# A change to a kernel

A Trainium2 kernel in Tile. Each change is traced through the code before it is run; then its result is given, and at the end why.

## The inputs

From the reference program:

~~~python
D_MODEL = 1024
BATCH = 1
SEQ = 128
DEPTH = 1
DEC_BATCH = 1
DEC_SEQ = 512
PAST_LEN = 128
GRID_W = 64
HEAD_DIM = 64
RW_HEADS = 8
RW_WIDTH = RW_HEADS * HEAD_DIM
NA_HEADS = 8
NA_WIDTH = NA_HEADS * HEAD_DIM
LORA_DECAY = 64
LORA_ICLR = 64
LORA_GATE = 128
NA_ROWS = 8
NA_COLS = 16
NA_QCOLS = 16
NA_KCOLS = 32
Q_BLOCK = 128
FF_HIDDEN = -(-8 * D_MODEL // (3 * 256)) * 256
RW_COLS = 3 * RW_WIDTH + 2 * LORA_DECAY + 2 * LORA_ICLR + LORA_GATE
NA_IN_COLS = 3 * NA_WIDTH
IN_COLS = RW_COLS + NA_IN_COLS + 2 * D_MODEL
RW_SPLITS = (RW_WIDTH, 2 * RW_WIDTH, 3 * RW_WIDTH,
             3 * RW_WIDTH + 2 * LORA_DECAY,
             3 * RW_WIDTH + 2 * LORA_DECAY + 2 * LORA_ICLR)
IN_SPLITS = (RW_COLS, RW_COLS + NA_IN_COLS, RW_COLS + NA_IN_COLS + D_MODEL)
RMS_EPS = 1e-6
GN_EPS = 64e-5
L2_EPS = 1e-12
NEG_INF = -1e30
kernel_name = "hybrid_rwkv7_natten_prefix_step"
~~~

The reference program's inputs, by name, type and shape:

~~~text
x_prompt: float32 [1, 128, 1024]
x_sample: float32 [1, 512, 1024]
state_rwkv: float32 [1, 1, 2, 8, 64, 64]
cache_na_k: float32 [1, 1, 128, 8, 64]
cache_na_v: float32 [1, 1, 128, 8, 64]
c: float32 [1, 1024]
c_ctx: float32 [1024]
norm1_g: float32 [1, 1024]
norm2_g: float32 [1, 1024]
w_ada: float32 [1, 1024, 6144]
b_ada: float32 [1, 6144]
w_in: float32 [1, 1024, 5504]
shift_mu: float32 [1, 2, 1920]
rw_w0: float32 [1, 2, 512]
rw_w_up: float32 [1, 2, 64, 512]
rw_a0: float32 [1, 2, 512]
rw_a_up: float32 [1, 2, 64, 512]
rw_g_up: float32 [1, 128, 512]
rw_k_k: float32 [1, 512]
rw_k_a: float32 [1, 512]
rw_r_k: float32 [1, 8, 64]
rw_ln_g: float32 [1, 512]
rw_ln_b: float32 [1, 512]
na_q_g: float32 [1, 64]
na_k_g: float32 [1, 64]
na_rpb: float32 [1, 8, 15, 31]
w_o_rwkv: float32 [1, 512, 1024]
w_o_na: float32 [1, 512, 1024]
w_out: float32 [1, 1024, 1024]
ffn_w1: float32 [1, 1024, 2816]
ffn_w3: float32 [1, 1024, 2816]
ffn_w2: float32 [1, 2816, 1024]
~~~

## The kernel

This version passes the check below. Parts that the changes do not touch are left out, as marked.

~~~python
from contextlib import ExitStack
import concourse.bass as bass
import concourse.tile as tile
from concourse import mybir
from concourse._compat import with_exitstack
F32 = mybir.dt.float32
F32R = mybir.dt.float32r
AF = mybir.ActivationFunctionType
ALU = mybir.AluOpType
PSUM = bass.MemoryType.PSUM
DRAM = bass.MemoryType.DRAM
P = 128
NT = 640
NS = 512
H2 = 320
DEC_C = 0.6065306597126334
# ... lines 17 to 27 stand in the diff
for _n, _w in (("mu0", 15), ("mu1", 15), ("w0", 8), ("a0", 8), ("kk", 4), ("ka", 4), ("rk", 4),
               ("lg", 4), ("lb", 4), ("qg", 1), ("kg", 1), ("n1", 8), ("n2", 8), ("bada", 48),
               ("c", 16)):
    CO[_n] = _o
# ... lines 32 to 35 left out
for _n, _w in (("ident", 128), ("blkj", 128), ("blk1", 128), ("strict", 64), ("incl", 64),
               ("blk2", 2), ("sel", 2), ("scan", 640), ("nam", 96)):
    KO[_n] = _o
    _o += _w
NCONST = _o
def V(ap, dims, off=0):
# ... lines 42 to 48 stand in the diff
    def open_pool(stack, name, bufs=1, space=None):
# ... lines 50 to 58 stand in the diff
        cn[0] += 1
        return f"{s}_{cn[0]}"
    K = cp.tile([P, NCONST], F32, name="K")
    C = cp.tile([P, NCOL], F32, name="C")
    sp.dma_start(C, cols)
    def kc(n, w, rows=slice(0, P)):
        return K[rows, KO[n]:KO[n] + w]
    def col(n, i=0, rows=slice(0, P)):
        return C[rows, CO[n] + i:CO[n] + i + 1]
    ident = kc("ident", 128)
# ... lines 69 to 78 stand in the diff
    def split(hi, lo, src):
        act.copy(hi, src)
        dve.tensor_tensor(out=lo, in0=src, in1=hi.bitcast(F32), op=ALU.subtract)
    def feat_gen(ps, chunk, act_hl, nk, t0, t1, width=128, wcol=0, k0=0):
        hi, lo = chunk
        xh, xl = act_hl
        n = 0
        for kt in range(nk):
            a = kt * width + wcol
            for (w, x) in ((hi, xh), (hi, xl), (lo, xh)):
                pe.matmul(ps[:, :t1 - t0], w[:, a:a + 128], x[:, k0 + kt, t0:t1],
                          start=n == 0, stop=n == 3 * nk - 1)
                n += 1
                yield
    def feat_mm(*args, **kw):
        for _ in feat_gen(*args, **kw):
            pass
    halves = ((0, H2), (H2, NT))
# ... lines 97 to 100 left out
    act.activation(ct_, cc, AF.Tanh, scale=0.5)
    dve.scalar_tensor_tensor(out=ct_, in0=ct_, scalar=1.0, in1=cc, op0=ALU.add, op1=ALU.mult)
    dve.tensor_scalar(out=cs[:, :, 0:2], in0=ct_, scalar1=0.5, scalar2=None, op0=ALU.mult)
    adr = dp.tile([2, 6144], F32, name="adr")
    tna_d = dp.tile([8, P, NT], F32, name="tna_d")
# ... lines 106 to 112 stand in the diff
        sp.dma_start(w, w_ada[kt * 128:(kt + 1) * 128, g * 2048:(g + 1) * 2048])
        return w
    def ada_mm(ps, w, kt):
        for j in range(4):
            pe.matmul(ps[32 * j:32 * j + 32, :], cs[:, kt, :], w[:, j * 512:(j + 1) * 512],
                      start=kt == 0, stop=kt == 7)
    mhalf = cp.tile([P, 16], F32, name="mhalf")
    pool.memset(mhalf, -0.5)
    def rms_rstd(pl, ssq, n, scale, eps, bufs=2):
# ... lines 122 to 128 left out
        act.activation(sq, x, AF.Square, accum_out=ssq)
# ... lines 130 to 133 left out
    def tok_block(pp, lhs_hl, chunks, kts, toks, tag="acc", bufs=5):
        pss = {i: pp.tile([P, 512], F32, tag=tag, bufs=bufs, name=nm("acc")) for i in toks}
        xh, xl = lhs_hl
        last = len(kts) - 1
        for ci, src in enumerate(chunks):
            hi, lo = wload(src)
            for k in range(2):
                ki = 2 * ci + k
                kt = kts[ki]
                for i in toks:
                    ts_ = slice(i * 128, (i + 1) * 128)
                    for n, (x, w) in enumerate(((xh, hi), (xl, hi), (xh, lo))):
                        pe.matmul(pss[i], x[:, kt, ts_], w[:, k * 512:(k + 1) * 512],
                                  start=ki == 0 and n == 0, stop=ki == last and n == 2)
        return pss
# ... lines 149 to 152 left out
    def derived():
# ... lines 154 to 157 left out
        dve.tensor_scalar(out=D[:, dhw0:dhw0 + 16], in0=C[:, CO["w0"]:CO["w0"] + 16], scalar1=0.5,
                          scalar2=None, op0=ALU.mult)
        dve.tensor_scalar(out=D[:, dhka:dhka + 4], in0=C[:, CO["ka"]:CO["ka"] + 4], scalar1=0.5,
                          scalar2=None, op0=ALU.mult)
        dve.tensor_scalar(out=D[:, dka1:dka1 + 4], in0=C[:, CO["ka"]:CO["ka"] + 4], scalar1=-0.5,
                          scalar2=1.0, op0=ALU.mult, op1=ALU.add)
        dve.tensor_scalar(out=D[:, dhrk:dhrk + 4], in0=C[:, CO["rk"]:CO["rk"] + 4], scalar1=0.5,
                          scalar2=None, op0=ALU.mult)
# ... lines 166 to 174 stand in the diff
    def hilo(n):
        return [hp.tile([P, 8, NT], F32R, tag=f"hp{i}", bufs=1, name=f"{n}{i}") for i in range(2)]
    hh, hl = hilo("h")
    with ExitStack() as s0:
        sb = open_pool(s0, "p0")
        pp = open_pool(s0, "pp0", bufs=4, space=PSUM)
# ... lines 181 to 197 left out
                ps = pp.tile([P, 512], F32, tag="tp", name=nm("xt"))
# ... lines 199 to 204 left out
        pc = pp.tile([P, 512], F32, tag="tp", name="pc")
        for q in range(4):
            pe.transpose(pc[:, q * 128:(q + 1) * 128], rows[:, q * 128:(q + 1) * 128], ident)
        A = sb.tile([P, 8, 2], F32, name="A")
# ... lines 209 to 215 left out
        for kt in range(8):
            t = sb.tile([P, NT], F32, tag="ht", bufs=2, name=nm("ht"))
            for g, (a, b) in enumerate(((0, 512), (512, NT))):
                act.activation(hh[:, kt, a:b], xT[:, kt, a:b], AF.Identity, bias=B[:, kt, g:g + 1],
                               scale=A[:, kt, g:g + 1])
# ... lines 221 to 224 left out
        U = usb.tile([P, 643], F32, tag=utag, bufs=ubufs, name=nm("U"))
# ... lines 226 to 242 left out
    def proj_shift(ci, out, ps_, usb, utag, ubufs):
        for _ in proj_gen(ci, out, ps_, usb, utag, ubufs, wload(w_rw[ci])):
            pass
    with ExitStack() as s1:
        sb = open_pool(s1, "p1")
# ... lines 248 to 272 left out
                    pst = pp.tile([P, 512], F32, tag="tp", name=nm("kc"))
# ... lines 274 to 295 left out
                    pst = pp.tile([P, 512], F32, tag="tp", name=nm("qt"))
# ... lines 297 to 321 left out
        with ExitStack() as s1b:
# ... lines 323 to 393 left out
            def mm1():
                return pp.tile([P, 512], F32, tag="mm", name=nm("mm"))
            def ada_gen():
                for g in (1, 2):
# ... lines 398 to 408 left out
                    for j in range(4):
                        b = 4 * g + j
                        sp.dma_start(adr[:, b * 512:(b + 1) * 512], rb[32 * j:32 * j + 2, :])
                    yield
            ada = ada_gen()
            def ada_some(n):
                for _ in range(n):
# ... lines 416 to 426 stand in the diff
            proj_shift(0, rt_, mm1, tb, "U", 2)
            ada_some(ADA)
            proj_shift(8, vp0[:, 64:704], mm1, tb, "U", 2)
            ada_some(18)
    with ExitStack() as s3:
        sb = open_pool(s3, "p3")
        pp = open_pool(s3, "pp3", bufs=2, space=PSUM)
        Nt = sb.tile([P, 64, 20], F32, name="Nt")
        Rt = sb.tile([P, 20, 64], F32, name="Rt")
        AKR = sb.tile([P, 2, 10, 3, 64], F32, name="AKR")
        Gr = sb.tile([P, 2, 10, 2, 64], F32, name="Gr")
        TOK = sb.tile([P, 2, 10, 2, 64], F32, name="TOK")
        ZSV = sb.tile([P, 10, 2, 2, 64], F32, name="ZSV")
        pool.memset(Nt, 0.0)
        pool.memset(Rt, 0.0)
        vp1 = sb.tile([P, 768], F32, name="vp1")
# ... lines 443 to 445 left out
            pool.memset(vp[d][:, 704:768], 0.0)
        v = vp0[:, 64:704]
        def t640(tag, bufs):
            return sb.tile([P, 643], F32, tag=tag, bufs=bufs, name=nm(tag))[:, :NT]
# ... lines 450 to 456 stand in the diff
            return ptile("fl")
        def tpps():
            return ptile("tp")
# ... lines 460 to 462 left out
            return ptile("Y")
        def c64(ap, d=0):
            if d == 0:
                return V(ap, [[64, 10], [1, 64]])
            return V(ap, [[-64, 10], [-1, 64]], 639)
        def inv_sqrt_bcast(sqt, scale, eps, ps_):
            ps = ps_()
            for i in range(5):
                pe.matmul(ps[:, 2 * i:2 * i + 2], sqt[:, i * 128:(i + 1) * 128], kc("blk2", 2),
                          start=True, stop=True)
            yield
            r = sb.tile([P, 10], F32, tag="r10", bufs=2, name=nm("r10"))
            dve.tensor_scalar(out=r, in0=ps[:, :10], scalar1=scale, scalar2=eps, op0=ALU.mult,
                              op1=ALU.add)
            pool.tensor_tensor(out=r, in0=r, in1=mhalf[:, :10], op=ALU.pow)
            yield
            act.copy(c64(sqt), V(r[:, :], [[1, 10], [0, 64]]))
            yield
            pa, pb = ps_(), ps_()
            for i in range(5):
                o = pa[:, i * 128:(i + 1) * 128] if i < 4 else pb[:, :128]
                pe.transpose(o, sqt[:, i * 128:(i + 1) * 128], ident)
            yield
            return pa, pb
        groups = (((0, 4), (4, 8), (8, 10)), ((2, 6), (6, 10), (0, 2)))
        def chunk_of(d, s):
            return s if d == 0 else (s + 2) % 10
        hrows = (slice(0, 64), slice(64, 128))
        def f5():
# ... lines 492 to 526 stand in the diff
                        else:
                            act.activation(dst[:, (1 - hf) * H2:(2 - hf) * H2],
# ... lines 529 to 534 stand in the diff
                                       op0=ALU.mult, op1=ALU.add)
                yield
                NK = sb.tile([P, 2, NT], F32, tag="nk5", bufs=1, name=nm("NK"))
                act.activation(NK[:, 1, :], ta, AF.Identity, scale=dcol(dhka, ct), bias=dcol(dka1, ct))
# ... lines 539 to 549 stand in the diff
                S.BK.append(BK)
                for h in range(2):
                    rr = hrows[h]
                    dve.scalar_tensor_tensor(out=BK[rr, :, h, :], in0=c64(NK[rr, 0, :]), scalar=-0.5,
# ... lines 554 to 562 left out
        def bonus(ct, S):
# ... lines 564 to 566 left out
            for hf in range(2):
                hs_ = slice(hf * H2, (hf + 1) * H2)
# ... lines 569 to 572 left out
        def akr(S, d):
            for h in range(2):
                rr = hrows[h]
# ... lines 576 to 579 left out
        def gram(S, d, gi, h):
            c0, c1 = groups[d][gi]
            n = c1 - c0
            own, oth = hrows[h], hrows[1 - h]
# ... lines 584 to 611 left out
        def btok(S, d, gi, h):
            c0, c1 = groups[d][gi]
            n = c1 - c0
            own = hrows[h]
# ... lines 616 to 620 left out
        def main(ct, S):
            for d in range(2):
                akr(S, d)
            for d in range(2):
                for gi in range(3):
                    for h in range(2):
                        gram(S, d, gi, h)
                        yield
                        vtok(S, d, gi, h)
                        yield
                    bd(S, d, gi)
            for d in range(2):
                for gi in range(3):
                    for h in range(2):
                        btok(S, d, gi, h)
                        yield
        def inv(ct, S):
            RL = sb.tile([P, 40, 32], F32, tag="nk5", bufs=1, name=nm("RL"))[:, :32, :]
            dve.transpose(RL, V(Nt[:, 0, :], [[20, 32], [1, 32]]))
            pool.affine_select(out=RL, in_=RL, pattern=[[1, 32], [-1, 32]], compare_op=ALU.is_gt,
                               fill=0.0, base=0, channel_multiplier=0)
            pool.memset(V(RL[:, 0, :], [[33, 32]]), 1.0)
            yield 2.5
            for s in range(1, 31):
# ... lines 645 to 650 left out
                dve.tensor_tensor(out=dst, in0=dst, in1=prv, op=ALU.add)
                yield 0.37 + n * s / 480
            RT = V(f5()[:, :], [[32, 32], [1, 32]])
# ... lines 654 to 660 stand in the diff
            for g in range(2):
                ph = tpps()
                phs.append(ph)
# ... lines 664 to 685 left out
        def chain(ct, S):
# ... lines 687 to 689 left out
            Y = {}
            for s in range(8):
                if s in (0, 4):
                    Y[0] = pp.tile([P, 512], F32, tag="Y", bufs=2, name=nm("Y"))
                if s == 0:
                    Y[1] = pp.tile([P, 512], F32, tag="Y", bufs=2, name=nm("Y"))
                items = [(s, d, chunk_of(d, s), d) for d in range(2)]
                if s < 2:
                    items += [(8 + s, d, chunk_of(d, 8 + s), 2 + d) for d in range(2)]
# ... lines 699 to 712 stand in the diff
                    if s < 7:
                        pool.tensor_tensor(out=zd[own, 0:2, :], in0=ZSV[own, s, :, h, :],
                                           in1=V(Dt[own, 0, :], [[12, 2], [0, 64]], s), op=ALU.mult)
                    if s == 0:
                        pool.memset(zd[own, 2:4, :], 0.0)
# ... lines 718 to 744 stand in the diff
                    for (sl, d, c, g) in todo:
# ... lines 746 to 752 stand in the diff
                            dve.tensor_tensor(out=V(ZSV[own, 1, 0, h, :], [[2048, 2], [128, 2], [1, 64]]),
                                              in0=V(px[own, :], [[128, 2], [64, 2], [1, 64]]),
                                              in1=V(zd[own, 0, :], [[128, 2], [64, 2], [1, 64]]), op=ALU.add)
                        else:
                            dve.tensor_tensor(out=ZSV[own, s + 1, :, h, :],
                                              in0=V(px[own, :], [[64, 2], [1, 64]]),
                                              in1=zd[own, 0:2, :], op=ALU.add)
                    if s == 1:
# ... lines 761 to 773 stand in the diff
                                      in1=V(Y[1][:, :], [[-1, 128]], 255), op=ALU.add)
                elif s == 3:
                    act.copy(y[:, 0:256], Y[0][:, 0:256])
                    act.copy(y[:, 256:512], V(Y[0][:, :], [[-1, 256]], 511))
                elif s == 7:
                    dve.tensor_tensor(out=y[:, 256:512], in0=y[:, 256:512], in1=Y[0][:, 0:256], op=ALU.add)
                    dve.tensor_tensor(out=y[:, 0:256], in0=y[:, 0:256],
# ... lines 781 to 787 stand in the diff
                pe.matmul(ps[:, :H2], kc("blkj", 128), y[:, hs_], start=True, stop=True)
                act.copy(yc[:, hs_], ps[:, :H2])
                act.activation(ysq[:, hs_], ps[:, :H2], AF.Square)
                yield
            pa, pb = yield from inv_sqrt_bcast(ysq, 1.0 / 64, 64e-5, chps)
            dve.tensor_tensor(out=yc[:, :512], in0=yc[:, :512], in1=pa[:, :512], op=ALU.mult)
            dve.tensor_tensor(out=yc[:, 512:], in0=yc[:, 512:], in1=pb[:, :128], op=ALU.mult)
            act.activation(yc, yc, AF.Identity, scale=col("lg", ct), bias=col("lb", ct))
            yield
            dve.tensor_tensor(out=yc, in0=yc, in1=S.bv, op=ALU.add)
            yield
# ... lines 799 to 805 stand in the diff
                yield
            if ct < 3:
                sp.dma_start(orw_d[ct], yc)
        def gate_gen(i, w):
            dst = trw_d[i] if i < 8 else tna_d[i - 8]
            for (a, b) in halves:
                t = sb.tile([P, H2], F32, tag="fl", bufs=2, name=nm("fl"))
# ... lines 813 to 815 left out
                sp.dma_start(dst[:, a:b], t)
        def o_load():
            o.extend(hilo("o"))
            for q in (4, 5, 6, 7, 0, 1, 2):
# ... lines 820 to 827 stand in the diff
            for c2 in range(2):
                c8 = 2 * cp + c2
                for (a, b) in halves:
                    t = sb.tile([P, H2], F32, tag="fl", bufs=2, name=nm("fl"))
                    sp.dma_start(t, tna_d[c8, :, a:b])
                    ps = flps()
# ... lines 834 to 849 stand in the diff
                while len(ws) < min(i + 2, len(units)):
                    ws.append(wload(units[len(ws)][0], pool))
                yield from units[i][1](ws[i])
        stage = [0, 0]
# ... lines 854 to 866 stand in the diff
                acc += rate * w
                for _ in range(int(acc)):
                    next(fill, None)
                acc -= int(acc)
                for i, (o_, r) in enumerate(others):
                    oacc[i] += r * w
                    while oacc[i] >= 1:
                        next(o_, None)
                        oacc[i] -= 1
            drain(fill)
        def state(ct):
            for h in range(2):
                own = hrows[h]
                sp.dma_start(ZSV[own, 0, :, h, :], stt[own, ct, :, :])
                pool.memset(ZSV[own, 8, :, h, :], 0.0)
        ms = tc.manual_schedule(engines=MANUAL) if MANUAL else ExitStack()
# ... lines 883 to 909 stand in the diff
    G = xpool.tile([P, 2, 1024], F32, name="G")
    m2 = xpool.tile([P, 8, 2], F32, name="m2")
    s2 = xpool.tile([P, 8, 2], F32, name="s2")
    def load_gate(b):
        ad = adr[:, :]
        for g in range(2):
            sp.dma_start(G[:, g, :], bass.AP(ad.tensor, ad.offset + g * 6144 + b * 512, [[0, P], [1, 1024]]))
    def add_gated(sb, ps, i, n, sl):
        g = 0 if i < 4 else 1
# ... lines 919 to 924 stand in the diff
        ml = ob.tile([P, 8, NT], F32R, name="ml")
# ... lines 926 to 951 stand in the diff
        sp.dma_start(arow, adr[:, 6 * 512:10 * 512])
        pc = pp.tile([P, 512], F32, tag="tp", name=nm("pc"))
        for kt in range(16):
            pe.transpose(pc[:, 2 * kt:2 * kt + 2], arow[:, kt * 128:(kt + 1) * 128], K[0:2, KO["ident"]:KO["ident"] + 2])
        dve.tensor_copy(s2, V(pc[:, :], [[2, 8], [1, 2]]))
        dve.tensor_scalar(out=m2, in0=V(pc[:, :], [[2, 8], [1, 2]], 16), scalar1=1.0, scalar2=None,
                          op0=ALU.add)
# ... lines 959 to 966 stand in the diff
                g = 0 if i < 4 else 1
                xn = tok_norm(sb, x2[i])
                for q in range(2):
                    ps = pp.tile([P, 512], F32, tag="tp", name=nm("xt"))
# ... lines 971 to 974 left out
                    for k in range(4):
                        kt = 4 * q + k
                        src = ps[:, k * 128:(k + 1) * 128]
                        if k < 2:
                            act.activation(t[:, k, :], src, AF.Identity, scale=m2[:, kt, g:g + 1],
                                           bias=s2[:, kt, g:g + 1])
# ... lines 981 to 1005 stand in the diff
                                             op1=ALU.mult)
                    dve.scalar_tensor_tensor(out=a, in0=a, scalar=0.5, in1=p3[:, :n], op0=ALU.mult,
                                             op1=ALU.mult)
                    split(uh[:, fi, a0:b0], ul[:, fi, a0:b0], a)
            nf = len(fts[part])
            for n in range(2):
                base = (0 if part == 0 else 12) + n * (6 if part == 0 else 5)
                pss = tok_block(pp, (uh, ul), [w2[base + q] for q in range(nf // 2)], list(range(nf)), range(5))
                for i in range(5):
                    sl = slice(n * 512, (n + 1) * 512)
# ... lines 1016 to 1019 left out
def _consts():
# ... lines 1021 to 1041 left out
    for ty, (j, band) in enumerate(((0, 0), (1, 8), (3, 32))):
        qc = 16 * j + np.arange(P)[:, None] // 8
        ws = np.clip(qc - 8, 0, 48)
        kk = band + np.arange(32)[None, :]
# ... lines 1046 to 1048 left out
def _layout(x):
# ... lines 1050 to 1058 left out
    parts = dict(mu0=cols(mu[0]), mu1=cols(mu[1]), w0=cols(x["rw_w0"][0]), a0=cols(x["rw_a0"][0]),
                 kk=cols(x["rw_k_k"][0]), ka=cols(x["rw_k_a"][0]), rk=cols(x["rw_r_k"][0]),
# ... lines 1061 to 1069 left out
    def coltiles(w, cb=128):
# ... lines 1071 to 1075 left out
    a["w_rw"] = hd([coltiles(w[:, :1920]), coltiles(w[:, 3456:])])
    a["w_qkv"] = pairs(w[:, 1920:3456], 512)
    a["w_o"] = hd([coltiles(x["w_o_rwkv"][0], 256), coltiles(x["w_o_na"][0], 256)])
    a["w_out"] = pairs(x["w_out"][0], 512)
# ... lines 1080 to 1088 stand in the diff
    a["rpbp"] = np.pad(x["na_rpb"][0][:, ::-1, ::-1].reshape(-1), 16)
    a["kgrow"] = x["na_k_g"]
    return {n: np.ascontiguousarray(v) for n, v in a.items()}
_OUTS = [(P, 1024), (NS, 1024), (4, P, 2, 64), (P, 512), (P, 512)]
def _build(arrays):
    import concourse.bacc as _bacc
    nc = _bacc.Bacc("TRN2", target_bir_lowering=False, num_devices=1)
    args = [nc.dram_tensor(f"in_{n}_dram", v.shape, mybir.dt.from_np(v.dtype), kind="ExternalInput").ap()
            for n, v in arrays.items()]
    args += [nc.dram_tensor(f"out_{i}_dram", s, F32, kind="ExternalOutput").ap()
# ... lines 1099 to 1102 left out
def kernel(**inputs):
# ... lines 1104 to 1107 left out
    yp, ys, st, k, v = (r.results[0][f"out_{i}_dram"] for i in range(len(_OUTS)))
    st = st.reshape(4, 2, 64, 2, 64).transpose(3, 0, 1, 4, 2).reshape(1, 1, 2, 8, 64, 64)
    return (yp.reshape(1, P, 1024), ys.reshape(1, NS, 1024), st,
            k.reshape(1, 1, P, 8, 64), v.reshape(1, 1, P, 8, 64))
~~~

## The check

Each version is built for the chip and then run in the instruction-level simulator with its race detector on. The run must end, and the outputs must be finite and agree with the reference within bounds. A version can fail by a data race, a semaphore race, a deadlock, NaN or inf, wrong values, a read of memory that it has not written, or a refusal by the build. The simulator fills memory that was never written with NaN and refuses most reads of bytes that still belong to an earlier tile. Tile gives a tile its slot at its first write; tiles of one tag take their slots in the order in which the code first writes them, while other ready work may be reordered; a deadlock over slots is found when the kernel is built. The race detector takes semaphore waits and drains, with what follows from them, as order. Queue order serves between TensorE's matmuls and transposes, except in the row-tile case below; on another engine it does not order a compute instruction's write after an earlier compute instruction's read, whatever the distance. It also counts as data races, when nothing orders them, two engines on one PSUM bank and 32-partition quadrant, reads included; two matmuls from different row tiles of one tiling mode into one bank and quadrant; and two Pool instructions in which different Q7 cores both read or both write the same 16 partitions, the cores being counted from each operand's start partition. A wait on an engine's compute instruction covers its earlier compute instructions. Most reads of SBUF or PSUM bytes last written under another tensor's name are refused, padding included.

## Change 1, to the kernel above

~~~diff
--- before.py
+++ after.py
@@ -17,11 +17,13 @@
 NFT = 22
 WST = 2
 ADA = 6
-FILL = ("k1", "g0 g1 g2 g3", "r1 v1", "k2", "g4 g5 g6 g7", "r2 v2", "k3", "g8 g9 g10 g11", "r3 v3",
-        "g12", "g13 g14 g15", "o0 o1", "o2 o3")
+XL, MT, FA = 3, 4, 3
 TCARGS = dict(schedule_with_timeline_sim=True)
-RP = 1.0
-IW, CW = 29.9, 31
+PRM = dict(
+    fill=("g0 g1", "g2", "r1 v1 k1", "g3 g4", "g5", "r2 v2 k2", "g6 g7", "g8", "r3 v3 k3", "g9 g10",
+          "g11", "g12 g13 g14 g15", "o0 o1 o2 o3", "w0 w1 w2 w3"),
+    pw=40, mw=36, iw=29.9, cw=31, ew=9, og=0.5, bg=0.1, rp=1.0,
+    pb=0, mb=24, ib=0, cb=0, x0e="d", ze="dd", y2=1, y1=1, h1=0.8, h2=1.3, h3=1, h4=1)
 MANUAL = {mybir.EngineType.PE}
 CO = {}
 _o = 0
@@ -42,7 +44,7 @@
     return bass.AP(ap.tensor, ap.offset + off, [list(ap.ap[0])] + [list(d) for d in dims])
 @with_exitstack
 def body(ctx: ExitStack, tc: tile.TileContext, xs, xp, cols, consts, w_ada, b_row, w_rw, w_qkv,
-         w_o, w_out, w13, w2, wup, aup, gup, stt, ck, cv, rpbp, kgrow,
+         w_o, w_out, w13, w2, lup, stt, ck, cv, rpbp, kgrow,
          y_p, y_s, o_st, o_k, o_v):
     nc = tc.nc
     pe, act, dve, pool, sp = nc.tensor, nc.scalar, nc.vector, nc.gpsimd, nc.sync
@@ -50,9 +52,14 @@
         if space is None:
             return stack.enter_context(tc.tile_pool(name=name, bufs=bufs, reuse_waits="tile"))
         return stack.enter_context(tc.tile_pool(name=name, bufs=bufs, reuse_waits="tile", space=space))
+    def right_pool(stack, name):
+        return stack.enter_context(tc.tile_pool(name=name, bufs=1, reuse_waits="tile", side="right"))
     cp = open_pool(ctx, "cp")
-    wp = open_pool(ctx, "wp")
-    hp = open_pool(ctx, "hp")
+    hstack = ExitStack()
+    hp = right_pool(hstack, "hp")
+    wpool = []
+    def weights(st, *bufs):
+        wpool.append((open_pool(st, nm("wp")),) + bufs)
     dp = open_pool(ctx, "dp", space=DRAM)
     cn = [0]
     def nm(s):
@@ -69,10 +76,11 @@
     def idh(h):
         return K[64 * h:64 * h + 64, KO["ident"] + 64 * h:KO["ident"] + 64 * h + 64]
     def wload(src, eng=None):
-        st = wp.tile([P, 1024], F32, tag="wst", bufs=WST, name=nm("wst"))
+        pl, nst, nhl = wpool[-1]
+        st = pl.tile([P, 1024], F32, tag="wst", bufs=nst, name=nm("wst"))
         sp.dma_start(st, src)
-        hi = wp.tile([P, 1024], F32R, tag="whi", bufs=2, name=nm("whi"))
-        lo = wp.tile([P, 1024], F32R, tag="wlo", bufs=2, name=nm("wlo"))
+        hi = pl.tile([P, 1024], F32R, tag="whi", bufs=nhl, name=nm("whi"))
+        lo = pl.tile([P, 1024], F32R, tag="wlo", bufs=nhl, name=nm("wlo"))
         act.copy(hi, st)
         (eng or dve).tensor_tensor(out=lo, in0=st, in1=hi.bitcast(F32), op=ALU.subtract)
         return hi, lo
@@ -106,7 +114,8 @@
     trw_d = dp.tile([8, P, NT], F32, name="trw_d")
     ona_d = dp.tile([4, P, NT], F32, name="ona_d")
     orw_d = dp.tile([3, P, NT], F32, name="orw_d")
-    mna_d = dp.tile([8, P, NT], F32, name="mna_d")
+    m_d = [dp.tile([P, NT], F32, name=f"m_d{i}") for i in range(8)]
+    mna_d = [dp.tile([P, NT], F32, name=f"mna_d{i}") for i in range(8)]
     vn_d = dp.tile([NS, 512], F32, name="vn_d")
     def ada_load(pl, g, kt, bufs):
         w = pl.tile([P, 2048], F32, tag="wa", bufs=bufs, name=nm("wa"))
@@ -166,9 +175,11 @@
         dve.tensor_scalar(out=D[:, dqg:dqg + 1], in0=col("qg"), scalar1=0.125, scalar2=None,
                           op0=ALU.mult)
     hs = ExitStack()
+    weights(ctx, WST, 2)
     kp = open_pool(hs, "kp")
     o = []
-    lor = kp.tile([P, 3, NT], F32, name="lor")
+    LX = [[kp.tile([P, NT], F32R, name=f"lx{i}{d}") for d in range(2)] for i in range(2)]
+    lg_ = kp.tile([P, NT], F32, name="lg_")
     rt_ = kp.tile([P, NT], F32, name="rt_")
     kt_ = kp.tile([P, NT], F32, name="kt_")
     vp0 = kp.tile([P, 768], F32, name="vp0")
@@ -416,11 +427,23 @@
                     next(ada, None)
             for i in range(3):
                 ada_some(ADA)
-                proj_shift(12 + i, lor[:, i, :], mm1, tb, "U", 2)
-            act.activation(lor[:, 0, :], lor[:, 0, :], AF.Tanh)
-            act.activation(lor[:, 2, :], lor[:, 2, :], AF.Tanh, scale=0.5)
-            dve.tensor_scalar(out=lor[:, 2, :], in0=lor[:, 2, :], scalar1=0.5, scalar2=0.5,
-                              op0=ALU.mult, op1=ALU.add)
+                lr = lg_ if i == 2 else tb.tile([P, NT], F32, tag="lr", bufs=1, name=nm("lr"))
+                proj_shift(12 + i, lr, mm1, tb, "U", 2)
+                if i == 2:
+                    act.activation(lr, lr, AF.Tanh, scale=0.5)
+                    dve.tensor_scalar(out=lr, in0=lr, scalar1=0.5, scalar2=0.5, op0=ALU.mult, op1=ALU.add)
+                    continue
+                if i == 0:
+                    act.activation(lr, lr, AF.Tanh)
+                ls = tb.tile([P, NT], F32, tag="ls", bufs=1, name=nm("ls"))
+                lh = tb.tile([P, NT], F32R, tag="lh", bufs=1, name=nm("lh"))
+                for d in range(2):
+                    sp.dma_start(ls[64 * d:64 * d + 64, :], lr[64 - 64 * d:128 - 64 * d, :])
+                act.copy(lh, ls)
+                for d in range(2):
+                    rr, ro = slice(64 * d, 64 * d + 64), slice(64 - 64 * d, 128 - 64 * d)
+                    act.copy(LX[i][d][rr, :], lr[rr, :])
+                    dve.tensor_tensor(out=LX[i][d][ro, :], in0=ls[ro, :], in1=lh[ro, :].bitcast(F32), op=ALU.subtract)
             ada_some(ADA)
             proj_shift(4, kt_, mm1, tb, "U", 2)
             ada_some(ADA)
@@ -450,7 +473,7 @@
         def pre_t():
             return t640("pre", 4)
         def out_t():
-            return t640("out", 3)
+            return t640("out", 2)
         def ptile(tag):
             return pp.tile([P, 512], F32, tag=tag, bufs=2, name=nm(tag))
         def flps():
@@ -492,35 +515,33 @@
             return sb.tile([P, 1280], F32, tag="f5", bufs=2, name=nm("f5"))
         class Ct:
             pass
+        def prep_load(ct, S):
+            upw = sb.tile([P, 4, 128], F32, tag="upw", bufs=1, name=nm("upw"))
+            sp.dma_start(V(upw[:, 0, :], [[1, 512]]), lup[ct, :, 0:512])
+            S.gup = sb.tile([P, 128], F32, tag="gup", bufs=2, name=nm("gup"))
+            sp.dma_start(S.gup, lup[ct, :, 512:640])
+            S.uh = sb.tile([P, 4, 128], F32R, tag="uh", bufs=1, name=nm("uh"))
+            S.ul = sb.tile([P, 2, 128], F32R, tag="ul", bufs=1, name=nm("ul"))
+            act.copy(S.uh, upw)
+            for d in range(2):
+                rr = hrows[d]
+                pool.tensor_tensor(out=S.ul[rr], in0=V(upw[rr, d, :], [[256, 2], [1, 128]]),
+                                   in1=V(S.uh[rr, d, :], [[256, 2], [1, 128]]).bitcast(F32), op=ALU.subtract)
         def prep(ct, S):
-            S.upw = sb.tile([P, 3, 128], F32, tag="upw", bufs=2, name=nm("upw"))
-            for i, w in enumerate((wup, aup, gup)):
-                sp.dma_start(S.upw[:, i, :], w[:, ct * 128:(ct + 1) * 128])
             S.Dt = sb.tile([P, 2, 10], F32, tag="Dt", bufs=2, name=nm("Dt"))
             S.bv = sb.tile([P, NT], F32, tag="bv", bufs=2, name=nm("bv"))
             S.P65 = [sb.tile([P, 10, 65], F32, tag="P65", bufs=2, name=nm("P65")) for _ in range(2)]
             S.BK = []
-            for d in range(2):
-                pool.memset(S.P65[d][:, :, 0:1], 1.0)
-            sqt = pre_t()
-            act.activation(sqt, kt_, AF.Square, scale=col("kk", ct))
-            yield
-            pa, pb = yield from inv_sqrt_bcast(sqt, 1.0, 1e-12, tpps)
-            S.kk = kk = sb.tile([P, NT], F32, tag="kk", bufs=1, name=nm("kk"))
-            dve.scalar_tensor_tensor(out=kk[:, :512], in0=kt_[:, :512], scalar=col("kk", ct),
-                                     in1=pa[:, :512], op0=ALU.mult, op1=ALU.mult)
-            dve.scalar_tensor_tensor(out=kk[:, 512:], in0=kt_[:, 512:], scalar=col("kk", ct),
-                                     in1=pb[:, :128], op0=ALU.mult, op1=ALU.mult)
-            yield
-            for d in range(2):
+            def lora(d, tw, ta):
                 drows = slice(64 * d, 64 * d + 64)
-                P65 = S.P65[d]
-                tw, ta = pre_t(), pre_t()
                 for (wi, bias, dst) in ((0, dcol(dhw0, 4 * d + ct), tw), (1, dcol(dha0, 4 * d + ct), ta)):
                     for hf in range(2):
                         ps = tpps()
-                        pe.matmul(ps[:, :H2], S.upw[drows, wi, :], lor[drows, wi, hf * H2:(hf + 1) * H2],
-                                  start=True, stop=True)
+                        x = LX[wi][d]
+                        pe.matmul(ps[:, :H2], S.uh[:, 2 * wi + d, :], x[:, hf * H2:(hf + 1) * H2],
+                                  start=True, stop=False)
+                        pe.matmul(ps[:, :H2], S.ul[drows, wi, :], x[drows, hf * H2:(hf + 1) * H2],
+                                  start=False, stop=True)
                         if d == 0:
                             act.activation(dst[:, hf * H2:(hf + 1) * H2], ps[:, :H2], AF.Tanh,
                                            bias=bias, scale=0.5)
@@ -529,6 +550,38 @@
                                            V(ps[:, :], [[-1, H2]], H2 - 1), AF.Tanh,
                                            bias=bias, scale=0.5)
                         yield
+            sqt = pre_t()
+            act.activation(sqt, kt_, AF.Square, scale=col("kk", ct))
+            yield
+            ps = tpps()
+            for i in range(5):
+                pe.matmul(ps[:, 2 * i:2 * i + 2], sqt[:, i * 128:(i + 1) * 128], kc("blk2", 2),
+                          start=True, stop=True)
+            yield
+            rk = sb.tile([P, 10], F32, tag="r10", bufs=2, name=nm("r10"))
+            dve.tensor_scalar(out=rk, in0=ps[:, :10], scalar1=1.0, scalar2=1e-12, op0=ALU.mult, op1=ALU.add)
+            pool.tensor_tensor(out=rk, in0=rk, in1=mhalf[:, :10], op=ALU.pow)
+            tt = [(pre_t(), pre_t())]
+            yield from lora(0, *tt[0])
+            act.copy(c64(sqt), V(rk[:, :], [[1, 10], [0, 64]]))
+            yield
+            pa, pb = tpps(), tpps()
+            for i in range(5):
+                o_ = pa[:, i * 128:(i + 1) * 128] if i < 4 else pb[:, :128]
+                pe.transpose(o_, sqt[:, i * 128:(i + 1) * 128], ident)
+            yield
+            S.kk = kk = sb.tile([P, NT], F32, tag="kk", bufs=1, name=nm("kk"))
+            dve.scalar_tensor_tensor(out=kk[:, :512], in0=kt_[:, :512], scalar=col("kk", ct),
+                                     in1=pa[:, :512], op0=ALU.mult, op1=ALU.mult)
+            dve.scalar_tensor_tensor(out=kk[:, 512:], in0=kt_[:, 512:], scalar=col("kk", ct),
+                                     in1=pb[:, :128], op0=ALU.mult, op1=ALU.mult)
+            yield
+            for d in range(2):
+                P65 = S.P65[d]
+                if d:
+                    tt.append((pre_t(), pre_t()))
+                    yield from lora(1, *tt[1])
+                tw, ta = tt[d]
                 dve.tensor_scalar(out=tw, in0=tw, scalar1=0.5, scalar2=0.5, op0=ALU.mult, op1=ALU.add)
                 cum = pre_t()
                 dve.tensor_tensor_scan(cum, kc("scan", 640), tw, 0.0,
@@ -539,11 +592,12 @@
                 dve.scalar_tensor_tensor(out=c64(NK[:, 0, :]), in0=c64(ta), scalar=1.0,
                                          in1=c64(S.kk[:, :], d), op0=ALU.add, op1=ALU.mult)
                 yield
-                Pin = pre_t()
+                Pin = tw
                 act.activation(Pin, cum, AF.Exp, scale=DEC_C)
                 dve.tensor_tensor(out=c64(NK[:, 1, :]), in0=c64(NK[:, 1, :]), in1=c64(kt_[:, :], d),
                                   op=ALU.mult)
                 yield
+                pool.memset(P65[:, :, 0:1], 1.0)
                 act.activation(P65[:, :, 1:65], c64(cum), AF.Exp, scale=-DEC_C)
                 act.copy(S.Dt[:, d, :], P65[:, :, 64])
                 BK = V(f5()[:, :], [[128, 10], [64, 2], [1, 64]])
@@ -654,7 +708,7 @@
             dve.transpose(RT, V(RL[:, 0, :], [[1, 32], [32, 32]]))
             T = V(f5()[:, :], [[32, 32], [1, 32]])
             dve.transpose(T, RL)
-            Hs = sb.tile([P, 20, 32], F32, tag="Hs", bufs=1, name=nm("Hs"))
+            Hs = sb.tile([P, 40, 32], F32, tag="nk5", bufs=1, name=nm("Hs"))
             lohi = [(slice(64 * h, 64 * h + 32), slice(64 * h + 32, 64 * h + 64)) for h in range(2)]
             yield 2
             phs = []
@@ -699,14 +753,24 @@
                 ng = len(items)
                 def ycol(sl, d):
                     return (d * 256 + (sl % 4) * 64) if sl < 8 else (d * 128 + (sl - 8) * 64)
+                def y1():
+                    for (sl, d, c, g) in items:
+                        for h in range(2):
+                            own = hrows[h]
+                            yt = Y[0] if sl < 8 else Y[1]
+                            yo = ycol(sl, d)
+                            pe.matmul(yt[own, yo:yo + 64], ZSV[own, sl, d, h, :], AKR[own, d, c, 2, :],
+                                      start=sl in (0, 4, 8) and d == 0, stop=False)
                 px = chps()
                 for (sl, d, c, g) in items:
                     for h in range(2):
                         pe.matmul(px[hrows[h], g * 64:g * 64 + 64], AKR[:, d, c, h, :],
                                   ZSV[:, sl, d, h, :], start=True, stop=True)
-                yield
+                if PRM["y1"]:
+                    y1()
+                yield PRM["h1"]
                 x0 = sb.tile([P, 4, 64], F32, tag="x0", bufs=2, name=nm("x0"))
-                dve.tensor_copy(x0[:, :ng, :], V(px[:, :], [[64, ng], [1, 64]]))
+                (act.copy if PRM["x0e"] == "a" else dve.tensor_copy)(x0[:, :ng, :], V(px[:, :], [[64, ng], [1, 64]]))
                 zd = sb.tile([P, 4, 64], F32, tag="zd", bufs=2, name=nm("zd"))
                 for h in range(2):
                     own = hrows[h]
@@ -718,27 +782,30 @@
                     elif s == 1:
                         pool.tensor_tensor(out=zd[own, 2:4, :], in0=ZSV[own, 9, :, h, :],
                                            in1=V(Dt[own, 0, :], [[2, 2], [0, 64]], 9), op=ALU.mult)
-                for (sl, d, c, g) in items:
-                    for h in range(2):
-                        own = hrows[h]
-                        yt = Y[0] if sl < 8 else Y[1]
-                        yo = ycol(sl, d)
-                        pe.matmul(yt[own, yo:yo + 64], ZSV[own, sl, d, h, :], AKR[own, d, c, 2, :],
-                                  start=sl in (0, 4, 8) and d == 0, stop=False)
+                if not PRM["y1"]:
+                    y1()
                 px = chps()
                 for (sl, d, c, g) in items:
                     for h in range(2):
                         own = hrows[h]
                         pe.matmul(px[own, g * 64:g * 64 + 64], Rt[own, 2 * sl + d, :],
                                   x0[own, g, :], start=True, stop=True)
-                yield
+                yield PRM["h2"]
                 for h in range(2):
                     own = hrows[h]
+                    zc = act.copy if PRM["ze"][h] == "a" else dve.tensor_copy
                     if s < 2:
-                        dve.tensor_copy(V(ZSV[own, s, 0, h, :], [[2048, 2], [128, 2], [1, 64]]),
+                        zc(V(ZSV[own, s, 0, h, :], [[2048, 2], [128, 2], [1, 64]]),
                                         V(px[own, :], [[128, 2], [64, 2], [1, 64]]))
                     else:
-                        dve.tensor_copy(ZSV[own, s, :, h, :], V(px[own, :], [[64, 2], [1, 64]]))
+                        zc(ZSV[own, s, :, h, :], V(px[own, :], [[64, 2], [1, 64]]))
+                def y2():
+                    for (sl, d, c, g) in items:
+                        for h in range(2):
+                            yt = Y[0] if sl < 8 else Y[1]
+                            yo = ycol(sl, d)
+                            pe.matmul(yt[hrows[h], yo:yo + 64], ZSV[:, sl, d, h, :], Gr[:, d, c, h, :],
+                                      start=False, stop=sl in (3, 7, 9) and d == 1)
                 todo = [i for i in items if i[0] != 7]
                 if todo:
                     px = chps()
@@ -746,7 +813,9 @@
                         for h in range(2):
                             pe.matmul(px[hrows[h], g * 64:g * 64 + 64], TOK[:, d, c, h, :],
                                       ZSV[:, sl, d, h, :], start=True, stop=True)
-                    yield
+                    if PRM["y2"]:
+                        y2()
+                    yield PRM["h3"]
                     for h in range(2):
                         own = hrows[h]
                         if s == 0:
@@ -761,13 +830,9 @@
                         dve.tensor_tensor(out=zf, in0=V(px[:, :], [[64, 2], [1, 64]], 128),
                                           in1=zd[:, 2:4, :], op=ALU.add)
                         sp.dma_start(o_st[ct], zf)
-                for (sl, d, c, g) in items:
-                    for h in range(2):
-                        yt = Y[0] if sl < 8 else Y[1]
-                        yo = ycol(sl, d)
-                        pe.matmul(yt[hrows[h], yo:yo + 64], ZSV[:, sl, d, h, :], Gr[:, d, c, h, :],
-                                  start=False, stop=sl in (3, 7, 9) and d == 1)
-                yield
+                if not (PRM["y2"] and todo):
+                    y2()
+                    yield PRM["h4"]
                 if s == 1:
                     act.copy(y[:, 512:640], Y[1][:, 0:128])
                     dve.tensor_tensor(out=y[:, 512:640], in0=y[:, 512:640],
@@ -781,7 +846,8 @@
                                       in1=V(Y[0][:, :], [[-1, 256]], 511), op=ALU.add)
         def out(ct, S):
             y = S.y
-            yc, ysq = out_t(), out_t()
+            yc = out_t()
+            ysq = sb.tile([P, 2, NT], F32, tag="nk5", bufs=1, name=nm("ysq"))[:, 0, :]
             for hf in range(2):
                 ps = chps()
                 hs_ = slice(hf * H2, (hf + 1) * H2)
@@ -799,7 +865,7 @@
             for hf in range(2):
                 hs_ = slice(hf * H2, (hf + 1) * H2)
                 ps = chps()
-                pe.matmul(ps[:, :H2], S.upw[:, 2, :], lor[:, 2, hs_], start=True, stop=True)
+                pe.matmul(ps[:, :H2], S.gup, lg_[:, hs_], start=True, stop=True)
                 dve.tensor_tensor(out=yc[:, hs_], in0=ps[:, :H2], in1=yc[:, hs_], op=ALU.mult)
                 if ct == 3:
                     split(o[0][:, 3, hs_], o[1][:, 3, hs_], yc[:, hs_])
@@ -820,8 +886,8 @@
                 t = sb.tile([P, 643], F32, tag="pre", bufs=4, name=nm("ot"))[:, :NT]
                 sp.dma_start(t, orw_d[q] if q < 4 else ona_d[q - 4])
                 act.copy(o[0][:, q, :], t)
-                pool.tensor_tensor(out=o[1][:, q, :], in0=t, in1=o[0][:, q, :].bitcast(F32),
-                                   op=ALU.subtract)
+                (dve if q % 2 else pool).tensor_tensor(out=o[1][:, q, :], in0=t, in1=o[0][:, q, :].bitcast(F32),
+                                                       op=ALU.subtract)
         def ona_gen(cp, w):
             if not o:
                 o_load()
@@ -834,16 +900,32 @@
                     yield from feat_gen(ps, w, o, 4, a, b, width=256, wcol=128 * c2, k0=4)
                     dve.scalar_tensor_tensor(out=t, in0=t, scalar=1.0, in1=ps[:, :b - a], op0=ALU.add,
                                              op1=ALU.mult)
-                    sp.dma_start(mna_d[c8, :, a:b], t)
+                    sp.dma_start(mna_d[c8][:, a:b], t)
+        def orw_gen(cp, w):
+            for c2 in range(2):
+                c8 = 2 * cp + c2
+                for (a, b) in halves:
+                    t = sb.tile([P, H2], F32, tag="fl", bufs=2, name=nm("fl"))
+                    sp.dma_start(t, trw_d[c8, :, a:b])
+                    m = pre_t()[:, :H2]
+                    sp.dma_start(m, mna_d[c8][:, a:b])
+                    ps = flps()
+                    yield from feat_gen(ps, w, o, 3, a, b, width=256, wcol=128 * c2)
+                    dve.scalar_tensor_tensor(out=t, in0=t, scalar=1.0, in1=ps[:, :b - a], op0=ALU.add,
+                                             op1=ALU.mult)
+                    pool.tensor_tensor(out=m, in0=m, in1=t, op=ALU.add)
+                    sp.dma_start(m_d[c8][:, a:b], m)
         def unit(g):
             i = int(g[1:])
+            if g[0] == "w":
+                return w_o[i], lambda w: orw_gen(i, w)
             if g[0] == "o":
                 return w_o[4 + i], lambda w: ona_gen(i, w)
             if g[0] == "g":
                 return w_rw[15 + i], lambda w: gate_gen(i, w)
             ci, dst = {"k": (4 + i, kt_), "r": (i, rt_), "v": (8 + i, v)}[g[0]]
             return w_rw[ci], lambda w: proj_gen(ci, dst, flps, sb, "pre", 4, w)
-        units = [unit(g) for stage in FILL for g in stage.split()]
+        units = [unit(g) for stage in PRM["fill"] for g in stage.split()]
         ws = []
         def filler(first, n):
             for i in range(first, first + n):
@@ -854,13 +936,15 @@
         def drain(g):
             for _ in g:
                 pass
-        def weave(gen, total, others=()):
-            n = len(FILL[stage[0]].split())
+        def weave(gen, total, burst=0, others=()):
+            n = len(PRM["fill"][stage[0]].split())
             fill = filler(stage[1], n)
             stage[0] += 1
             stage[1] += n
-            rate = 48.5 * n / total
+            rate = max(48.5 * n - burst, 0) / total
             acc = 0.0
+            for _ in range(burst):
+                next(fill, None)
             oacc = [0.0 for _ in others]
             for w in gen:
                 w = 1.0 if w is None else w
@@ -883,27 +967,28 @@
         with ms:
             act.copy(vp1[:, 64:704], V(v, [[-1, 640]], 639))
             S = Ct()
-            drain(prep(0, S))
+            prep_load(0, S)
+            weave(prep(0, S), PRM["pw"], PRM["pb"])
             og = iter(())
             for ct in range(4):
                 bg = bonus(ct, S)
-                weave(main(ct, S), 36, ((og, 0.5), (bg, 0.1)))
+                weave(main(ct, S), PRM["mw"], PRM["mb"], ((og, PRM["og"]), (bg, PRM["bg"])))
                 drain(og)
                 drain(bg)
-                weave(inv(ct, S), IW)
+                weave(inv(ct, S), PRM["iw"], PRM["ib"])
                 state(ct)
                 if ct < 3:
+                    act.copy(vp1[:, 64:704], V(v, [[-1, 640]], 639))
                     S2 = Ct()
+                    prep_load(ct + 1, S2)
                     pg = prep(ct + 1, S2)
                 else:
                     S2, pg = None, iter(())
-                weave(chain(ct, S), CW, ((pg, RP),))
+                weave(chain(ct, S), PRM["cw"], PRM["cb"], ((pg, PRM["rp"]),))
                 drain(pg)
-                if ct < 3:
-                    act.copy(vp1[:, 64:704], V(v, [[-1, 640]], 639))
                 og = out(ct, S)
                 S = S2
-            weave(og, 9)
+            weave(og, PRM["ew"])
     hs.close()
     xpool = open_pool(ctx, "xpool")
     x2 = [xpool.tile([P, 1024], F32, name=f"x2_{i}") for i in range(5)]
@@ -919,6 +1004,7 @@
         tt = sb.tile([P, 512], F32, tag="tt", bufs=2, name=nm("tt"))
         dve.tensor_tensor(out=tt, in0=ps, in1=G[:, g, sl], op=ALU.mult)
         dve.tensor_tensor(out=x2[i][:, sl], in0=x2[i][:, sl], in1=tt, op=ALU.add)
+    h2stack = ctx.enter_context(ExitStack())
     with ExitStack() as s4:
         ob = open_pool(s4, "p4m")
         mh = ob.tile([P, 8, NT], F32R, name="mh")
@@ -926,26 +1012,29 @@
         with ExitStack() as s4a:
             sb = open_pool(s4a, "p4a")
             pp = open_pool(s4a, "pp4a", bufs=3, space=PSUM)
+            wr = w_o[0:4, :, 768:1024].rearrange("c p n -> p c n")
+            wo = wload(wr)
+            for c8 in range(8):
+                m = sb.tile([P, NT], F32, tag="m", bufs=MT, name=nm("m"))
+                t = sb.tile([P, NT], F32, tag="t", bufs=MT, name=nm("t"))
+                sp.dma_start(m, m_d[c8])
+                sp.dma_start(t, trw_d[c8])
+                for (a, b) in halves:
+                    ps = pp.tile([P, 512], F32, tag="tp", name=nm("pw"))
+                    feat_mm(ps, wo, o, 1, a, b, wcol=128 * c8, k0=3)
+                    dve.scalar_tensor_tensor(out=t[:, a:b], in0=t[:, a:b], scalar=1.0,
+                                             in1=ps[:, :b - a], op0=ALU.add, op1=ALU.mult)
+                    dve.tensor_tensor(out=m[:, a:b], in0=m[:, a:b], in1=t[:, a:b], op=ALU.add)
+                    act.copy(mh[:, c8, a:b], m[:, a:b])
+                    pool.tensor_tensor(out=ml[:, c8, a:b], in0=m[:, a:b], in1=mh[:, c8, a:b].bitcast(F32),
+                                       op=ALU.subtract)
             for i in range(5):
                 sp.dma_start(x2[i], xs[i * 128:(i + 1) * 128, :] if i < 4 else xp)
-            for cpair in range(4):
-                wo = wload(w_o[cpair])
-                for c2 in range(2):
-                    c8 = 2 * cpair + c2
-                    m = sb.tile([P, NT], F32, tag="m", bufs=2, name=nm("m"))
-                    t = sb.tile([P, NT], F32, tag="t", bufs=2, name=nm("t"))
-                    sp.dma_start(m, mna_d[c8])
-                    sp.dma_start(t, trw_d[c8])
-                    for (a, b) in halves:
-                        ps = pp.tile([P, 512], F32, tag="tp", name=nm("pw"))
-                        feat_mm(ps, wo, o, 4, a, b, width=256, wcol=128 * c2)
-                        dve.scalar_tensor_tensor(out=t[:, a:b], in0=t[:, a:b], scalar=1.0,
-                                                 in1=ps[:, :b - a], op0=ALU.add, op1=ALU.mult)
-                        dve.tensor_tensor(out=m[:, a:b], in0=m[:, a:b], in1=t[:, a:b], op=ALU.add)
-                        split(mh[:, c8, a:b], ml[:, c8, a:b], m[:, a:b])
-        h2h, h2l = hilo("h2")
+        hstack.close()
+        h2p = right_pool(h2stack, "h2p")
+        h2 = [[h2p.tile([P, 8, w], F32R, name=f"h2{g}{i}") for i in range(2)] for g, w in ((0, 384), (1, 256))]
         sb = open_pool(s4, "p4")
-        pp = open_pool(s4, "pp4", bufs=2, space=PSUM)
+        pp = open_pool(ctx, "pp4", bufs=3, space=PSUM)
         load_gate(4)
         dve.tensor_scalar(out=G, in0=G, scalar1=0.5, scalar2=None, op0=ALU.mult)
         arow = sb.tile([2, 2048], F32, name="arow")
@@ -959,8 +1048,7 @@
         dve.tensor_tensor(out=m2, in0=m2, in1=V(C[:, :], [[1, 8], [0, 2]], CO["n2"]), op=ALU.mult)
         for toks in ((0, 1, 2), (3, 4)):
             for n in range(2):
-                pss = tok_block(pp, (mh, ml), [w_out[4 * n + q] for q in range(4)], list(range(8)), toks,
-                                bufs=6)
+                pss = tok_block(pp, (mh, ml), [w_out[4 * n + q] for q in range(4)], list(range(8)), toks)
                 for i in toks:
                     add_gated(sb, pss[i], i, n, slice(n * 512, (n + 1) * 512))
             for i in toks:
@@ -981,25 +1069,30 @@
                         else:
                             dve.tensor_scalar(out=t[:, k, :], in0=src, scalar1=m2[:, kt, g:g + 1],
                                               scalar2=s2[:, kt, g:g + 1], op0=ALU.mult, op1=ALU.add)
-                    split(h2h[:, 4 * q:4 * q + 4, i * 128:(i + 1) * 128],
-                          h2l[:, 4 * q:4 * q + 4, i * 128:(i + 1) * 128], t)
+                    gi, o_ = (0, i * 128) if i < 3 else (1, i * 128 - 384)
+                    split(*[h2[gi][p_][:, 4 * q:4 * q + 4, o_:o_ + 128] for p_ in range(2)], t)
     with ExitStack() as s5:
         sb = open_pool(s5, "p5")
-        pp = open_pool(s5, "pp5", bufs=3, space=PSUM)
         load_gate(10)
         fts = [list(range(0, 12)), list(range(12, 22))]
         for part in range(2):
             uh = sb.tile([P, 12, NT], F32R, tag="uh", bufs=1, name=nm("uh"))
             ul = sb.tile([P, 12, NT], F32R, tag="ul", bufs=1, name=nm("ul"))
-            for fi, ft in enumerate(fts[part]):
+            tk = ((0, 384), (384, NT))
+            order = [(fi, tk) for fi in range(len(fts[part]))]
+            if part == 0:
+                order[:FA] = [(fi, (r,)) for r in tk for fi in range(FA)]
+            for oi, (fi, ranges) in enumerate(order):
+                tag, nb = ("acc", 5) if part == 0 and oi < FA else ("tp", 3)
+                ft = fts[part][fi]
                 w1 = wload(w13[2 * ft])
                 w3 = wload(w13[2 * ft + 1])
-                for (a0, b0) in ((0, 384), (384, NT)):
+                for (a0, b0) in ranges:
                     n = b0 - a0
-                    p1 = pp.tile([P, 512], F32, tag="mm", name=nm("f1"))
-                    feat_mm(p1, w1, (h2h, h2l), 8, a0, b0)
-                    p3 = pp.tile([P, 512], F32, tag="mm", name=nm("f3"))
-                    feat_mm(p3, w3, (h2h, h2l), 8, a0, b0)
+                    p1 = pp.tile([P, 512], F32, tag=tag, bufs=nb, name=nm("f1"))
+                    feat_mm(p1, w1, h2[a0 > 0], 8, 0, n)
+                    p3 = pp.tile([P, 512], F32, tag=tag, bufs=nb, name=nm("f3"))
+                    feat_mm(p3, w3, h2[a0 > 0], 8, 0, n)
                     a = sb.tile([P, 384], F32, tag="a", bufs=3, name=nm("a"))[:, :n]
                     act.activation(a, p1[:, :n], AF.Tanh, scale=0.5)
                     dve.scalar_tensor_tensor(out=a, in0=a, scalar=1.0, in1=p1[:, :n], op0=ALU.add,
@@ -1080,9 +1173,9 @@
     a["w13"] = np.stack([coltiles(x["ffn_w1"][0]), coltiles(x["ffn_w3"][0])], 1).reshape(2 * NFT, P, 1024)
     f2 = x["ffn_w2"][0]
     a["w2"] = hd([pairs(f2[:1536], 512), pairs(f2[1536:], 512)])
-    a["wup"] = x["rw_w_up"][0].reshape(P, 512)
-    a["aup"] = x["rw_a_up"][0].reshape(P, 512)
-    a["gup"] = x["rw_g_up"][0]
+    up = [np.concatenate([w[0, d]] * 2) for w in (x["rw_w_up"], x["rw_a_up"]) for d in range(2)]
+    up.append(x["rw_g_up"][0])
+    a["lup"] = np.stack(up, 1).reshape(P, 5, 4, 128).transpose(2, 0, 1, 3).reshape(4, P, 640)
     a["stt"] = x["state_rwkv"][0, 0].reshape(2, 4, 2, 64, 64).transpose(2, 4, 1, 0, 3).reshape(P, 4, 2, 64)
     a["ck"] = x["cache_na_k"][0, 0].reshape(P, 512)
     a["cv"] = x["cache_na_v"][0, 0].reshape(P, 512)
~~~

### Trace

1. The diff, hunk by hunk.
- Constants: `FILL`, `RP`, `IW`, `CW` go into `PRM`; `XL, MT, FA` are new.
- `hp` becomes a right-side pool; `wload` takes its pool from `wpool`; `mna_d` becomes eight DRAM tiles, and `m_d`, eight more, is new.
- `lor` becomes `LX` (four F32R tiles) plus `lg_`, filled through `lr`, `ls`, `lh`.
- `prep_load` is new; `prep` is reordered, with `Pin = tw`; `out` drops to 2 slots; `Hs` and `ysq` join tag `nk5`.
- `chain` moves the Y matmuls into `y1` and `y2`.
- `orw_gen` is new; `weave` gains `burst`; the `vp1` copy moves ahead of `chain`.
- The p4 phase multiplies only k-tile 3 of `o`; `h2` is split into 384 and 256 columns; `pp4` lives on in the FFN; `lup` replaces three inputs.

2. Is the LoRA split right? `ls[64d:64d+64]` receives `lr[64-64d:128-64d]`, so `ls[ro]` equals `lr[rr]`. For d=0, `LX[i][0]` rows 0..63 hold the rounded value and rows 64..127 its remainder; d=1 is mirrored. `lup` concatenates each 64-row weight twice, giving both halves the same weight. The K=128 matmul with `S.uh[:, 2 * wi + d, :]` forms Whi(xhi+xlo), and the K=64 one with `S.ul[drows, wi, :]` adds Wlo·xhi. The `up` order w0, w1, a0, a1, g matches index 2wi+d, and the view `[[256, 2], [1, 128]]` from `upw[rr, d, :]` picks the same. `lup[ct, :, 512:640]` is the gate. Values and written partitions agree.

3. Do those two matmuls conflict in one bank? One spans all rows, the other a 64-row tile, so they are not two row tiles of one tiling mode. The first has start true, the second false; on the Trainium skill's PSUM page the second adds where the bits are set, and matmuls complete in program order. Closed.

4. Stage count: weave runs prep once, then main, inv, chain four times, then the last out: 1+12+1 = 14. `fill` has 14 strings. g0..g7 (`trw_d`) precede w0..w3, and g8..g15 (`tna_d`) precede o0..o3. `r1 v1 k1` fall in inv(0), after main(0) and a drained `bonus`; the printed parts of inv and chain read none of `rt_`, `kt_`, `v`. The `vp1` copy follows v1 and precedes main(1). For ct=3 nothing is copied. Order is sound.

5. Slots in `prep`: tag `pre` has 4. `sqt`, `tw`, `ta`, `cum` fill them. `lora(1)` needs two more; `sqt` ends at its transposes, `ta` at the `NK` product, and `tw` serves as `Pin`, all before `lora(1)` in code. The gates woven there use `fl`, not `pre`. In inv the U tiles use `pre` with prep drained. PSUM `tp` has 2: the norm tile is read before lora, and `pa, pb` are requested after lora(0)'s tiles have been read. No cycle over slots appears.

6. `nk5`, one slot: NK(d=0), NK(d=1), RL, Hs, then the next NK, with `ysq` in `out`. out(ct) is woven into main(ct+1), after prep(ct+1) is drained and before inv(ct+1). Does RL outlive Hs's first write? The last printed RL read is `dve.transpose(T, RL)`, before it. Hs grows from 20 to 40 blocks without a slice; its uses lie in left-out lines and nothing printed indexes it whole.

7. Chain: s=0 runs px, `y1`, x0, zd, px, then `zc` overwrites `ZSV[own, s]`. `y1` and zd come ahead of that overwrite; `y2` reads the new contents after it. Start flags still fall on slots 0, 4, 8 with d=0. At s=3 `y2` precedes the copies from Y[0]; at s=4 a third Y tile finds a free slot, Y[1] having been last read at s=1 and Y[0] at s=3. At s=7 `todo` is empty and the last branch issues `y2` before the final adds. Each `y2` is issued exactly once. Closed.

8. Output projection: `orw_gen` covers k-tiles 0..2 of `o` (loaded by `o_load` from `orw_d` 0..2, written by outs drained before chain 3). k-tile 3 comes from out(3) and is used in p4. `wr` puts pair c at columns 256c, so `wcol=128 * c8` gives c8=0 column 0, c8=5 column 640, c8=7 column 896. Sum and gate factor distribute. One question: `sp.dma_start(st, src)` now joins [128,1024] to [128,4,256]. Element counts and order agree, each run is 256 contiguous floats, and dim 0 is the partition on the SBUF side. Whether the builder demands equal dims is not printed; the code flattens `upw` for its own load, a mild warning.

9. FFN: `order[:FA]` replaces three entries by six: fi 0,1,2 on columns 0..384, then on 384..640; later fi take both. Each pair is met once. `h2[a0 > 0]` selects group 0 or 1 with local columns 0..n; tokens 0..2 write 0..384, and 3, 4 write 0..256 of group 1. PSUM: acc 5 + tp 3 = 8 banks, and `pp4a` has closed with `s4a`.

10. Space in p3, bytes. Printed: AKR 15360, Gr, TOK, ZSV 30720, Nt, Rt 10240, vp1 3072, pre and out 15432, f5 10240, nk5 5120, kk, bv, P65 12880, LoRA weights 6144, fl, x0, zd 6656; with hp 40960, wp 24576, kp 20992 that is about 202392. K and C add 5600, so near 208000, against about 212992 usable on the Trainium skill's SBUF page. Left-out tags also count, so no exact total forms. Net growth is about +5120 (kp) +3072 −2572 −2560 = 3060. It is narrow, and the trims look matched to it.

11. Pools: `hstack.close()` follows the last read of `o`, and `h2p` then opens on that side; `pp4` sits on `ctx` in PSUM, apart from p4's SBUF order. The Pool subtraction in `prep_load` has all operands starting on the same partition.

12. Weighing: no certain fault emerges. The riskiest new accesses are the [128,4,256] load in `wload` and the p3 space, both possible build refusals. Arithmetic closes through `wcol=128 * c8`, and slot order through `Pin = tw`. The forecast is a pass.

Verdict before the run: it passes the check (chance of passing: 71 in 100).

### Result

The version passed the check.

## Why change 1 passed

A near version produced NaN or inf:

~~~text
NonfiniteError: m_d4_81 has 81920 nan elements, 100%
~~~

From that version to this one:

~~~diff
--- before.py
+++ after.py
@@ -22,5 +22,5 @@
 PRM = dict(
     fill=("g0 g1", "g2", "r1 v1 k1", "g3 g4", "g5", "r2 v2 k2", "g6 g7", "g8", "r3 v3 k3", "g9 g10",
-          "g11", "g12 g13", "g14 g15 o0 o1 o2", "o3 w0 w1", "w2 w3"),
+          "g11", "g12 g13 g14 g15", "o0 o1 o2 o3", "w0 w1 w2 w3"),
     pw=40, mw=36, iw=29.9, cw=31, ew=9, og=0.5, bg=0.1, rp=1.0,
     pb=0, mb=24, ib=0, cb=0, x0e="d", ze="dd", y2=1, y1=1, h1=0.8, h2=1.3, h3=1, h4=1)
@@ -1015,6 +1015,4 @@
             wr = w_o[0:4, :, 768:1024].rearrange("c p n -> p c n")
             wo = wload(wr)
-            for i in range(5):
-                sp.dma_start(x2[i], xs[i * 128:(i + 1) * 128, :] if i < 4 else xp)
             for c8 in range(8):
                 m = sb.tile([P, NT], F32, tag="m", bufs=MT, name=nm("m"))
@@ -1031,4 +1029,6 @@
                     pool.tensor_tensor(out=ml[:, c8, a:b], in0=m[:, a:b], in1=mh[:, c8, a:b].bitcast(F32),
                                        op=ALU.subtract)
+            for i in range(5):
+                sp.dma_start(x2[i], xs[i * 128:(i + 1) * 128, :] if i < 4 else xp)
         hstack.close()
         h2p = right_pool(h2stack, "h2p")
~~~

The easiest break was the count of `fill` strings against `weave` calls. Each `weave` takes one string: `n = len(PRM["fill"][stage[0]].split())`, then `stage[0] += 1`. The calls are one for `prep(0, S)`, three in each of four trips of `ct`, and one for the last `og`: 1 + 12 + 1 = 14. The passing tuple has ten strings on its first line and four on its second, so the fourteenth, `"w0 w1 w2 w3"`, runs in the last weave, and that weave's `drain(fill)` finishes it.

The near version has five strings after the first ten, 15 in all. No fifteenth call exists, and nothing in the code compares the two counts, so `"w2 w3"` was never issued. `orw_gen` writes `c8 = 2 * cp + c2`; w2 and w3 would write `m_d[4]` to `m_d[7]`. The read `sp.dma_start(m, m_d[c8])` first meets an unwritten tile at c8 = 4. The message names just that: `m_d4_81`, 81920 = 128 × 640 elements, 100% NaN. The simulator's NaN fill of unwritten memory is the checker's rule; that every unit must be consumed before the read comes from the code.

On a chip. No chip run of this version is shown, and a pass in the simulator leaves that open.

The trace in hindsight. The forecast was right. Step 4 decided it: 1+12+1 = 14 weaves against 14 strings, with each unit placed in order; step 8 adds that `orw_gen` supplies k-tiles 0..2 and that p4 adds k-tile 3. The byte sums of step 10 recount correctly. Steps 4, 6 and 10 rested partly on left-out lines: the unprinted parts of inv and chain, the uses of `Hs`, and the tags missing from the space sum. The result settles, for this build and simulator, the [128,1024] to [128,4,256] load in `wload` and the p3 space.

To carry over. When work is handed out as a list of stages consumed by a fixed number of calls, count the list entries against the calls, and check that the last stage, with every tile it writes, is reached before those tiles are read.
